# A change to a kernel

A Trainium2 kernel in Tile. Each change is traced through the code before it is run; then its result is given, and at the end why.

## The inputs

From the reference program:

~~~python
D_MODEL = 1024
BATCH = 1
SEQ = 256
DEPTH = 1
D_RNN = 1024
N_RNN_BLOCKS = 16
RNN_BLOCK = D_RNN // N_RNN_BLOCKS
CONV_WIDTH = 4
LRU_C = 8.0
N_HEADS = 16
N_KV_HEADS = 4
HEAD_DIM = 64
ROT_DIM = HEAD_DIM // 4
ROPE_THETA = 500000.0
N_IDX_HEADS = 8
IDX_DIM = 64
IDX_ROT_DIM = IDX_DIM // 4
TOPK_MAX = 256
Q_BLOCK = 128
D_FF = -(-8 * D_MODEL // (3 * 256)) * 256
EPS = 1e-6
IN_SPLITS = (D_RNN, D_RNN, N_HEADS * HEAD_DIM, N_KV_HEADS * HEAD_DIM, N_KV_HEADS * HEAD_DIM,
             N_IDX_HEADS * IDX_DIM, IDX_DIM, N_IDX_HEADS, D_MODEL, D_MODEL)
D_IN = sum(IN_SPLITS)
DEPTH_2 = 2
GRID_W = 64
CTX_LEN = 256
ROPE_THETA_2 = 10000.0
A_Q_HEADS = 8
A_KV_HEADS = 2
A_WIDTH = A_Q_HEADS * HEAD_DIM
A_KV_WIDTH = A_KV_HEADS * HEAD_DIM
B_WIDTH = D_MODEL // 2
B_WINDOWS = (2, 4, 8, 16)
B_GROUPS = len(B_WINDOWS)
B_GROUP_W = B_WIDTH // B_GROUPS
EVEN_IN = A_WIDTH + 2 * A_KV_WIDTH + B_WIDTH
EVEN_MIX = A_WIDTH + B_WIDTH
C_Q_HEADS = 16
C_KV_HEADS = 4
WINDOW = 128
def setup_inputs(seed=0):
    out = dict(first_inputs(seed))
    for name, value in second_inputs(seed + 1).items():
        if name != "x":
            out[name + "_2"] = value
    return out
def setup_inputs(seed=0):
    import zlib
    import numpy as np
    out = dict(_drawn_inputs(seed))
    spreads = {}
    factors = {'rg_b_a': 8.0,
     'rg_b_x': 8.0,
     'g_pre_mix_2': 5.108,
     'g_post_mix_2': 4.486,
     'g_pre_ffn_2': 3.269,
     'g_post_ffn_2': 4.762,
     'we_q_gain_2': 8.0,
     'we_k_gain_2': 8.0,
     'we_pool_scale_2': 3.35,
     'wo_sink_2': 8.0}
    for name, (base, spread) in spreads.items():
        noise = np.random.default_rng([zlib.crc32(name.encode()), seed]).standard_normal(out[name].shape)
        drawn = base * np.exp(spread * noise) if base else spread * noise
        out[name] = __import__('jax').numpy.asarray(drawn.astype(out[name].dtype))
    for name, factor in factors.items():
        out[name] = (out[name] * factor).astype(out[name].dtype)
    return out
~~~

## The kernel

This version passes the check below. Parts that the changes do not touch are left out, as marked.

~~~python
import math
from contextlib import ExitStack
import numpy as np
import concourse.bass as bass
import concourse.tile as tile
from concourse import mybir
from concourse._compat import with_exitstack
F32 = mybir.dt.float32
F32R = mybir.dt.float32r
BF = mybir.dt.bfloat16
AF = mybir.ActivationFunctionType
OP = mybir.AluOpType
AX = mybir.AxisListType
P = 128
D = 1024
S = 256
# ... lines 17 to 51 left out
def tile_two_blocks(ctx: ExitStack, tc: tile.TileContext, T, out, dbg=None):
    nc = tc.nc
    PS = bass.MemoryType.PSUM
    cst = ctx.enter_context(tc.tile_pool(name="cst", bufs=1))
    wp = ctx.enter_context(tc.tile_pool(name="wp", bufs=1))
    ap_ = ctx.enter_context(tc.tile_pool(name="act", bufs=1))
    ps = ctx.enter_context(tc.tile_pool(name="ps", bufs=1, space=PS))
    dr = ctx.enter_context(tc.tile_pool(name="dr", bufs=1, space=bass.MemoryType.DRAM))
    def level(pool, n):
        pool.tile([P, n // 4], F32, name="level")
    level(ctx.enter_context(tc.tile_pool(name="lev", bufs=1, side="right")), 96)
    NB = {"M": 2, "D": 4, "F": 2}
    def bank(tag, name="pb"):
        return ps.tile([P, 512], F32, tag=tag, name=name, bufs=NB[tag])
    def dump(name, ap):
        if dbg is not None and name in dbg:
            nc.sync.dma_start(dbg[name], ap)
    def bc_row(src, n, parts=P):
# ... lines 70 to 84 left out
    def columns(name, parts):
        rows = cst.tile([P, P], F32, tag="rows", name=name + "_r")
        nc.vector.memset(rows, 0.0)
        offs, r = [], 0
        for src in parts:
# ... lines 90 to 104 left out
    O_GM, O_GF, O_CW, O_CB, O_BA, O_BX, O_LAM = o1
    class Side:
        def __init__(self):
            self.queue, self.due, self.busy = [], 0.0, False
        def start(self, gen, every):
            self.queue.append((gen, every))
        def tick(self, us):
            if self.busy:
                return
            self.due += us
            while self.queue and self.due >= self.queue[0][1]:
                gen, every = self.queue[0]
                self.due -= every
                self.busy = True
                if next(gen, self) is self:
                    self.queue.pop(0)
                    if not self.queue:
                        self.due = 0.0
                self.busy = False
# ... lines 124 to 130 stand in the diff
    wpool = {"m": wp}
    apool = {"m": ap_}
    def after(ins, prev):
        tc.add_manual_dep(ins.ins, prev.ins.name,
                          mybir.DependencyInfo(mybir.DependencyClass.NoSync, mybir.DependencyReason.DATA),
                          reason="order")
    ahead, held = [], {s: [] for s in "mf"}
    def wraw(src, a, b, s):
        raw = wpool[s].tile([P, CH[s]], F32, tag=s + "raw", name=s + "raw", bufs=RAWB[s])
        nc.sync.dma_start(raw[:, :a * b].rearrange("p (a b) -> p a b", a=a), src)
        return raw
    def wload(src, a, b, s):
        pool = wpool[s]
        fl = a * b
        assert fl <= CH[s]
        raw = ahead.pop(0) if ahead else wraw(src, a, b, s)
        hi = pool.tile([P, CH[s]], F32R, tag=s + "hi", name=s + "hi", bufs=HLB[s])
        lo = pool.tile([P, CH[s]], F32R, tag=s + "lo", name=s + "lo", bufs=HLB[s])
        ins = split(hi[:, :fl], lo[:, :fl], raw[:, :fl])
        if held[s]:
            for one, two in zip(ins, held[s].pop(0)):
                if two is not None:
                    after(one, two)
        return (hi[:, :fl].rearrange("p (a b) -> p a b", a=a),
                lo[:, :fl].rearrange("p (a b) -> p a b", a=a))
    def wview(W, k0, kn, c0, n):
        return W[k0 * P:(k0 + kn) * P, c0:c0 + n].rearrange("(k p) n -> p k n", p=P)
    def wcols(W, c0, n, s, kstep=None, k0=0, k1=8):
        kstep = kstep or CH[s] // n
        res = []
        while k0 < k1:
            kn = min(kstep, k1 - k0)
            hi, lo = wload(wview(W, k0, kn, c0, n), kn, n, s)
            res += [(hi[:, k], lo[:, k]) for k in range(kn)]
# ... lines 165 to 171 stand in the diff
                wh, wl = w[k]
                nc.tensor.matmul(dst, wh, xh[:, k], start=(k == 0), stop=False)
                nc.tensor.matmul(dst, wh, xl[:, k], start=False, stop=False)
                ins = nc.tensor.matmul(dst, wl, xh[:, k], start=False, stop=(k == 7))
        return ins
    def prod_w(W, c0, xh, xl, s, tag):
        pb = bank(tag).rearrange("p (t n) -> p t n", t=2)
        for t in range(2):
            prod_w1(W, c0 + t * P, [(xh, xl, pb[:, t])], s)
        return pb
    def mm_x(dst, xh_k, xl_k, wh, wl, first, last):
        nc.tensor.matmul(dst, xh_k, wh, start=first, stop=False)
# ... lines 184 to 190 stand in the diff
            k1 = min(k0 + step, 8)
            w = wcols(W, c0, n, s, step, k0, k1)
            for i in range(2):
                for k in range(k0, k1):
                    mm_x(dst[i], xh[:, k, i * P:(i + 1) * P], xl[:, k, i * P:(i + 1) * P],
                         w[k - k0][0], w[k - k0][1], k == 0, k == 7)
        return dst
    def evac2(dst, src):
        for i in range(2):
            nc.scalar.activation(dst[:, i], src[i], AF.Copy)
    def late_room(pool, n):
        return lambda dt, name: pool.tile([P, D], dt, tag="late", name=name, bufs=2 * n + 1)
    class Late:
        def __init__(self, src, room):
            self.shape, self.room = dict(a=src.shape[1], b=src.shape[2]), room
            self.raw = room(F32, "traw")
            nc.sync.dma_start(self.raw.rearrange("p (a b) -> p a b", **self.shape), src)
        def split(self):
            self.parts = [self.room(F32R, "t" + j) for j in "hl"]
            for ins in split(*self.parts, self.raw):
                tc.keep_in_program_order(ins)
            self.parts = [t.rearrange("p (a b) -> p a b", **self.shape) for t in self.parts]
            return self.parts
    def lead(W, c0, rooms):
        return [Late(wview(W, 4 * j, 4, c0, 256), rooms[j]) for j in range(2)]
    class Down:
        def __init__(self, W, nk, more=0):
            self.W, self.nk, self.n = W, nk, 0
            self.y, self.tail, self.more, self.kept = None, [], more, []
        def keep(self, k, room):
            self.kept.append(Late(self.W[k * P:(k + 1) * P, None, :], room))
        def mms(self, i, hs, n, w, hk, lk):
            for h in hs:
                mm_x(self.y[i][h], hk[:, i * P:(i + 1) * P], lk[:, i * P:(i + 1) * P],
                     w[0][:, 0, h * 512:(h + 1) * 512], w[1][:, 0, h * 512:(h + 1) * 512],
                     n == 0, n == self.nk - 1)
# ... lines 227 to 233 stand in the diff
                w = wload(self.W[k * P:(k + 1) * P, :].rearrange("p (a n) -> p a n", a=1), 1, D, "m")
            one = (self.n, w, hk, lk)
            self.n += 1
            if self.n > self.nk - 3 - self.more:
                self.tail.append(one)
            else:
                for i in range(2):
                    self.mms(i, range(2), *one)
            if self.n == self.nk:
                for i in range(2):
                    for one in self.tail[:-2]:
                        self.mms(i, range(2), *one)
                    for h in range(2):
                        for one in self.tail[-2:]:
                            self.mms(i, (h,), *one)
    def split(hi, lo, src):
        return (nc.scalar.activation(hi, src, AF.Copy),
                nc.vector.tensor_sub(lo, src, hi.bitcast(F32)))
    def rstd_of(pieces, junk, n, fac, s):
        acc = cst.tile([P, 2], F32, tag=s + "acc", name="acc", bufs=3)
        for j, a in enumerate(pieces):
            nc.scalar.activation(junk[:, :a.shape[-1]], a, AF.Square, accum_out=acc[:, j:j + 1])
        ms = cst.tile([P, 1], F32, tag=s + "ms", name="ms", bufs=3)
        if len(pieces) == 2:
            sm = cst.tile([P, 1], F32, tag=s + "sm", name="sm", bufs=3)
            nc.vector.tensor_add(sm, acc[:, 0:1], acc[:, 1:2])
        else:
            sm = acc[:, 0:1]
        nc.vector.tensor_scalar(ms, sm, 1.0 / n, EPS / (fac * fac), OP.mult, OP.add)
        rs = cst.tile([P, 1], F32, tag=s + "rs", name="rs", bufs=3)
        nc.gpsimd.tensor_tensor(rs, ms, mhalf[:, :1], op=OP.pow)
        return rs
# ... lines 266 to 272 stand in the diff
        for c4 in range(2):
            pb = bank(tag).rearrange("p (c n) -> p c n", c=4)
            for c in range(4):
                ins = nc.tensor.transpose(pb[:, c], t[:, (4 * c4 + c) * P:(4 * c4 + c + 1) * P], ident)
                if prev is not None:
# ... lines 278 to 284 stand in the diff
                    nc.scalar.activation(f[:, c], pb[:, c], AF.Identity,
                                         bias=0.0 if B is None else B[:, k:k + 1], scale=A[:, k:k + 1])
                elif B is None:
                    nc.vector.tensor_scalar(f[:, c], pb[:, c], A[:, k:k + 1], None, OP.mult)
                else:
                    nc.vector.tensor_scalar(f[:, c], pb[:, c], A[:, k:k + 1], B[:, k:k + 1],
                                            OP.mult, OP.add)
            last = split(xh[:, cs, ii], xl[:, cs, ii], f)
        return last
    def norm_T(src, A, B, s, tag):
        xh, xl = wide(s, "xT")
        if s == "f":
            t2 = apool[s].tile([P, 2, D], F32, tag="ftmp", name="xn2")
        for i in range(2):
            t = t2[:, i] if s == "f" else ap_.tile([P, D], F32, tag="mtmp", name="xn", bufs=2)
            norm_tile(src[:, i], i, A, B, s, tag, xh, xl, t)
        return xh, xl
    def post_tile(y, fac, G, xi, s, t, junk):
        rs = rstd_of(y, junk, D, fac, s)
        for h in range(2):
            sl = slice(h * 512, (h + 1) * 512)
            nc.vector.tensor_mul(t[h], y[h], G[:, sl])
        for h in range(2):
            sl = slice(h * 512, (h + 1) * 512)
            nc.vector.scalar_tensor_tensor(xi[:, sl], t[h], rs, xi[:, sl], OP.mult, OP.add)
    def post_norm_f(yc, fac, G, xt):
        for i in range(2):
# ... lines 312 to 318 stand in the diff
        for i in range(2):
# ... lines 320 to 326 stand in the diff
            held["m"].extend([last] * hold)
            return xh, xl
    def gain_row(src, name, s="m"):
        g = apool[s].tile([P, D], F32, tag=s + "G", name=name, bufs=1)
        nc.sync.dma_start(g, bc_row(src, D))
        return g
    def swiglu(t, pb):
        nc.scalar.activation(t, pb[:, 0], AF.Tanh, scale=0.5)
        nc.vector.scalar_tensor_tensor(t, t, 1.0, pb[:, 0], OP.add, OP.mult)
        nc.vector.tensor_mul(t, t, pb[:, 1])
    def ffn_main(xh, xl, Wg, g0, Wu, u0, Wd, more=None, first=(None, None), rows=None):
        dn = Down(Wd, 22)
        prev, c0 = [], 0
        with ExitStack() as fx:
            fp = fx.enter_context(tc.tile_pool(name="ffn", bufs=1, side="right"))
            def hidden(c, t):
                hh = fp.tile([P, S], F32R, tag="fh", name="fh", bufs=3)
                hl = fp.tile([P, S], F32R, tag="fl", name="fl", bufs=3)
                split(hh, hl, t)
                return c, hh, hl
            if rows is not None:
                prev = [hidden(c, t) for c, t in enumerate(rows(fp))]
                c0 = 2
            for c in range(c0, 23):
                cur = []
                if c < 22:
                    pb = bank("M").rearrange("p (t n) -> p t n", t=2)
                    io = [(xh, xl, pb)]
                    w = first[:2] if c == 0 else (None, None)
                    if more is not None:
                        po = first[2] if c == 0 else bank("F").rearrange("p (t n) -> p t n", t=2)
                        if c:
                            io.insert(0, (more[0], more[1], po))
                    prod_w1(Wg, g0 + c * P, [(a, b, d[:, 0]) for a, b, d in io], "m", w[0])
                    prod_w1(Wu, u0 + c * P, [(a, b, d[:, 1]) for a, b, d in io], "m", w[1])
                    t = fp.tile([P, S], F32, tag="ft", name="ft", bufs=2)
                    swiglu(t, pb)
                    if more is not None:
                        swiglu(more[2][:, c], po)
                    cur = [hidden(c, t)]
                for one in prev:
# ... lines 368 to 373 stand in the diff
            ii = slice(i * P, (i + 1) * P)
            for t in range(2):
                for k in range(8):
                    wh, wl = ws[t][k // 4].parts
                    ins = mm_x(pbs[i][:, t], xh[:, k, ii], xl[:, k, ii], wh[:, k % 4], wl[:, k % 4],
                               k == 0, k == 7)
            return ins
        xh, xl = boundary(y, fac, G, A, B, hold, lambda a, b: part(a, b, 0))
        part(xh, xl, 1)
        def rows(fp):
            pt = bank("F").rearrange("p (c n) -> p c n", c=2)
            for i in range(2):
                t = fp.tile([P, S], F32, tag="ft", name="ft", bufs=2)
                swiglu(t, pbs[i])
                for c in range(2):
                    nc.tensor.transpose(pt[:, c, i * P:(i + 1) * P], t[:, c * P:(c + 1) * P], ident)
            return [pt[:, c] for c in range(2)]
        return xh, xl, rows
    def rope_partial(bp, v, h, i):
        a = v[:, :, 0:16]
        t1 = bp.tile([P, 8, 16], F32, tag="rp1", name="rp1", bufs=2)
        t2 = bp.tile([P, 8, 16], F32, tag="rp2", name="rp2", bufs=2)
        cb = rope1[:, i, 0][:, None, :].to_broadcast([P, h, 16])
        s1 = rope1[:, i, 1, 0:8][:, None, :].to_broadcast([P, h, 8])
        s2 = rope1[:, i, 1, 8:16][:, None, :].to_broadcast([P, h, 8])
        nc.vector.tensor_mul(t1[:, :h], a, cb)
# ... lines 400 to 445 stand in the diff
                            ins = nc.vector.tensor_scalar(acc[:, r_], raw, col, None, OP.mult)
                        else:
                            ins = nc.vector.scalar_tensor_tensor(acc[:, r_], raw, col, acc[:, r_],
# ... lines 449 to 459 stand in the diff
                nc.vector.tensor_mul(gr[o:o + 64], bm[o:o + 64], gp[o:o + 64])
                for j in range(2):
                    nc.sync.dma_start(gd[:, b - 1, j * 512:(j + 1) * 512],
                                      gr[o + 32 * j:o + 32 * j + 2])
            pt = bank("F").rearrange("p (n m) -> p n m", n=4)
            for n in range(4):
                nc.tensor.transpose(pt[:, n], bm[:, n * P:(n + 1) * P], ident)
            for r_ in range(2):
# ... lines 468 to 473 stand in the diff
                nc.vector.scalar_tensor_tensor(A[:, f_], modT[:, r_, 24 * f_ + 8:24 * f_ + 16], 1.0,
                                               v2[:, og + 8 * l:og + 8 * l + 8], OP.add, OP.mult)
            res.append([(A[:, f_], modT[:, r_, 24 * f_:24 * f_ + 8], gd[r_, f_]) for f_ in range(2)])
    mods = [[], []]
    W = T["w_in"][0]
    ahead += [wraw(wview(W, k, min(3, 8 - k), 3584, 292), min(3, 8 - k), 292, "m") for k in (0, 3, 6)]
    xh, xl = norm_T(x, vc[:, O_GM:O_GM + 8], None, "m", "D")
    v2, o2 = columns("v2", [T["g_pre_mix_2"].rearrange("l (r p) -> (l r) p", p=P),
                            T["g_pre_ffn_2"].rearrange("l (r p) -> (l r) p", p=P),
                            vrows(T["we_pool_scale_2"][0]), vrows(T["c_2"][0]), vrows(T["c_ctx_2"])])
    O_PM, O_PF, O_PS, O_C, O_CC = o2
    assert O_CC == O_C + 8
    sil = cst.tile([P, 16], F32, name="sil")
    nc.scalar.activation(sil, v2[:, O_C:O_C + 16], AF.Tanh, scale=0.5)
    nc.vector.scalar_tensor_tensor(sil, sil, 1.0, v2[:, O_C:O_C + 16], OP.add, OP.mult)
    sst = cst.tile([P, 8, 32], F32, name="sst")
    nc.vector.memset(sst, 0.0)
# ... lines 491 to 497 stand in the diff
    with ExitStack() as bx:
        bp = bx.enter_context(tc.tile_pool(name="b1", bufs=1, side="right"))
        lam = vc[:, O_LAM:O_LAM + 8]
        sp = [bp.tile([P, 8], F32, name=f"sp{j}") for j in range(5)]
        nc.vector.tensor_scalar(sp[0], lam, -1.0, None, OP.mult)
        nc.vector.tensor_tensor(sp[1], lam, sp[0], op=OP.min)
        nc.scalar.activation(sp[2], sp[1], AF.Exp)
        nc.vector.tensor_scalar_add(sp[3], sp[2], 2.0)
        nc.vector.reciprocal(sp[3], sp[3])
# ... lines 507 to 514 left out
        nc.vector.scalar_tensor_tensor(sp[0], sp[4], 2.0, sp[0], OP.mult, OP.add)
# ... lines 516 to 566 left out
        pb = bank("M")
# ... lines 568 to 606 left out
        qT = ba.tile([P, 8, S], F32, tag="qT", name="qT")
        pk = prod_x(W, 3072, 256, xh, xl, "m", "D")
        kd = bp.tile([P, 2, 4, 2, 64], F32, tag="e4", name="kd")
# ... lines 610 to 686 left out
        for b4 in range(2):
# ... lines 688 to 690 left out
            e4 = bp.tile([P, 4, S], F32, tag="e4", name="e4")
            for c2 in range(2):
                px = prod_w(W, (b4 * 2 + c2) * 256, xh, xl, "m", "M")
                for t in range(2):
# ... lines 695 to 712 left out
                    nc.scalar.activation(a4[:, u], ta, AF.Exp, bias=nsp4[:, c:c + 1],
                                         scale=nsp4[:, c:c + 1])
# ... lines 715 to 722 left out
            for c2 in range(2):
                pg = prod_w(W, 1024 + (b4 * 2 + c2) * 256, xh, xl, "m", "M")
                us = slice(2 * c2, 2 * c2 + 2)
# ... lines 726 to 737 left out
    dn = Down(T["w_o"][0], 8, 3)
# ... lines 739 to 741 left out
    mg1 = ba.tile([P, 8, S], F32, tag="qT", name="mg1")
# ... lines 743 to 747 left out
        nc.scalar.activation(tg, pg, AF.Tanh, scale=0.5)
# ... lines 749 to 755 left out
        pb = prod_w(T["w_att_out"][0], c * 256, aTh, aTl, "m", "M")
        tg = ba.tile([P, 2, S], F32, tag="tg", name="tg", bufs=2)
        nc.scalar.activation(tg, pg, AF.Tanh, scale=0.5)
# ... lines 759 to 761 left out
    graw = ba.tile([P, 2 * D], F32, tag="qT", name="graw")
# ... lines 763 to 771 left out
    xh, xl, rows = boundary_ffn(dn.y, 0.5, gpost1, vc[:, O_GF:O_GF + 8], None, 2, (lws[:2], lws[2:]))
# ... lines 773 to 776 left out
    cps, cks, cxs = ExitStack(), ExitStack(), ExitStack()
    cp = cps.enter_context(tc.tile_pool(name="cp", bufs=1))
    ck = cks.enter_context(tc.tile_pool(name="ck", bufs=1))
    cx = cxs.enter_context(tc.tile_pool(name="cx", bufs=1))
# ... lines 781 to 803 left out
    def rope_axial(pool, s, v, h, tb):
        t1 = pool.tile([P, 4, 64], F32, tag=s + "ra", name="ra", bufs=1)[:, :h]
        t2 = pool.tile([P, 4, 64], F32, tag=s + "rb", name="rb", bufs=1)[:, :h]
# ... lines 807 to 815 left out
        ssq = pool.tile([P, 8], F32, tag=s + "hs", name="hs", bufs=2)
# ... lines 817 to 825 left out
    def to_T(src, dst, n, tag, scale=1.0):
# ... lines 827 to 835 left out
    def attend(pool, s, npair, qT, keys, vals, ah, al, tags, mask=None, nsink=None, pb_=2, tb_=2,
# ... lines 837 to 859 left out
                pt = big.tile([P, 2, nk], F32, tag=s + "P", name="Pm", bufs=pb_)
# ... lines 861 to 939 left out
    def even_q(pool, s, xh, xl, rope):
        qT = pool.tile([P, 4, S], F32, tag=s + "qT", name="qTe")
        fin = []
        def finish(qt, c):
            even_fin(pool, s, [qt[:, i].rearrange("p (h d) -> p h d", d=64) for i in range(2)],
                     "we_q_gain_2", rope)
            to_T(lambda t, i: qt[:, i, t * P:(t + 1) * P], qT[:, 2 * c:2 * c + 2], 2, PT_[s], scale=0.125)
# ... lines 947 to 957 left out
    def pool_u(pool, s, xh, xl, dtag):
        dT = pool.tile([P, 4, S], F32, tag=dtag[0], name="dT", bufs=dtag[1])
        E = 8
        for c in range(2):
            pu = prod_w(T["we_in_2"][0], 768 + c * 256, xh, xl, s, PT_[s])
            yield
            for t in range(2):
# ... lines 965 to 968 left out
                u = pool.tile([P, S + 2 * E], F32, tag=s + "P", name="up", bufs=2)
# ... lines 970 to 972 left out
                prev, lo, hi = u, 0, S + 2 * E
                step = 0
                ww = 1
                while ww < w:
                    a_, b_ = (1, 0) if ww == 1 else (ww // 2, ww // 2)
                    lo, hi = lo + a_, hi - b_
                    nx = pool.tile([P, S + 2 * E], F32, tag=s + "PT", name="us", bufs=2)
                    nc.vector.tensor_add(nx[:, lo:hi], prev[:, lo - a_:hi - a_], prev[:, lo + b_:hi + b_])
                    prev = nx
# ... lines 982 to 1015 left out
    vale = lambda kvt: (lambda k, kv: kvt[:, k, 128 + kv * 64:192 + kv * 64])
    valo = lambda v: (lambda k, kv: v[:, k, kv * 64:kv * 64 + 64])
    def down_f(W, nk, part, yc):
        for h in range(2):
            bk = [bank("F") for i in range(2)]
            for k in range(nk):
                wh, wl = wload(W[k * P:(k + 1) * P, h * 512:(h + 1) * 512]
                               .rearrange("p (a n) -> p a n", a=1), 1, 512, "f")
                hk, lk = part(k)
                for i in range(2):
                    mm_x(bk[i], hk[:, i * P:(i + 1) * P], lk[:, i * P:(i + 1) * P], wh[:, 0], wl[:, 0],
                         k == 0, k == nk - 1)
            for i in range(2):
                nc.scalar.activation(yc[:, i, h * 512:(h + 1) * 512], bk[i], AF.Copy)
    def gain_f(src):
        g = cp.tile([P, D], F32, tag="fxTl", name="fG")
        nc.sync.dma_start(g, bc_row(src, D))
        return g
    wpl = ck.tile([P, 4, P], F32, name="wpl")
    nc.sync.dma_start(wpl, T["we_pool_2"][0].rearrange("g c d -> c g d"))
    kTc = [ck.tile([P, 2, S], F32R, name=f"kTc{j}") for j in range(2)]
    kvc = ck.tile([P, 2, S], F32, name="kvc")
# ... lines 1038 to 1043 stand in the diff
        qTc = yield from even_q(cx, "f", ch, cl, False)
        yield
        dTc = yield from pool_u(cx, "f", ch, cl, ("fdT", 1))
        yield
        cah, cal = wide("f", "ca")
        pool_y("f", dTc, wpl, cah, cal)
        yield
        yield from attend(cx, "f", 4, qTc, [kTc], [vale(kvc)], cah, cal, ("F", "F", "F"))
        res += [cah, cal]
    def run(gen):
        try:
            while True:
# ... lines 1056 to 1066 stand in the diff
    (Am, Bm, Gm), (Af, Bf, Gf) = mods[0][RX]
# ... lines 1068 to 1073 stand in the diff
    kvx = mp.tile([P, 2, S], F32, name="kvx")
    dT = run(pool_u(mp, "m", xh, xl, ("mP", 2)))
    run(even_kv(mp, "m", xh, xl, True, kTx, kvx))
# ... lines 1077 to 1087 stand in the diff
    Wf = T["w_ffn_in_2"][0]
    first = []
    def ctx_first(xh, xl):
        po = bank("F").rearrange("p (t n) -> p t n", t=2)
        first.extend([wcols(Wf, 0, P, "m"), wcols(Wf, 2816, P, "m"), po])
        side.busy = True
        for t in range(2):
# ... lines 1095 to 1114 stand in the diff
    l1 = ExitStack()
    mp = l1.enter_context(tc.tile_pool(name="l1", bufs=1, side="right"))
    level(mp, 64)
    def hid_part(k):
        hh = hp.tile([P, S], F32R, tag="chh", name="chh", bufs=2)
        hl = hp.tile([P, S], F32R, tag="chl", name="chl", bufs=2)
        split(hh, hl, hid[:, k])
        return hh, hl
    yc = cp.tile([P, 2, D], F32, tag="ftmp", name="yc")
    down_f(T["w_ffn_out_2"][0], 22, hid_part, yc)
    post_norm_f(yc, 0.5, gain_f(Gfc), xc_)
    (Amc, Bmc, _), _ = mods[1][RC]
    ch, cl = norm_T(xc_, Amc, Bmc, "f", "F")
    kTc1, vc1 = odd_kv(hp, "f", ch, cl, False, mp, "fP")
    nsk = mp.tile([P, 16], F32, name="nsk")
    nc.sync.dma_start(nsk, bc_row(T["wo_sink_2"][0], 16))
    nc.vector.tensor_scalar_mul(nsk, nsk, -1.0)
    kTx, vx = odd_kv(mp, "m", xh, xl, True, mp, "mqt")
    qT = mp.tile([P, 8, S], F32, name="qTo")
    cps.close()
    Wf = T["w_ffn_in_2"][1]
    room = late_room(l1.enter_context(tc.tile_pool(name="l1w", bufs=1, side="right")), 6)
    lbs = ExitStack()
    lb = lbs.enter_context(tc.tile_pool(name="l1b", bufs=1))
    ah, al = wide("m", "a1")
# ... lines 1140 to 1150 left out
    dn = Down(T["wo_out_2"][0], 8, 2)
# ... lines 1152 to 1162 left out
    xh, xl, rows = boundary_ffn(dn.y, 1.0, gain_row(Gm, "gm1"), Af, Bf, 2, (lws[:2], lws[2:]))
# ... lines 1164 to 1176 left out
def kernel(**inputs):
# ... lines 1178 to 1185 left out
    arrays, T = {}, {}
    for n, a in host.items():
        arrays[f"in_{n}_dram"] = a
        T[n] = nc.dram_tensor(f"in_{n}_dram", a.shape, mybir.dt.from_np(a.dtype),
# ... lines 1190 to 1195 left out
~~~

## The check

Each version is built for the chip and then run in the instruction-level simulator with its race detector on. The run must end, and the outputs must be finite and agree with the reference within bounds. A version can fail by a data race, a semaphore race, a deadlock, NaN or inf, wrong values, a read of memory that it has not written, or a refusal by the build. The simulator fills memory that was never written with NaN and refuses most reads of bytes that still belong to an earlier tile. Tile gives a tile its slot at its first write; tiles of one tag take their slots in the order in which the code first writes them, while other ready work may be reordered; a deadlock over slots is found when the kernel is built. The race detector takes semaphore waits and drains, with what follows from them, as order. Queue order serves between TensorE's matmuls and transposes, except in the row-tile case below; on another engine it does not order a compute instruction's write after an earlier compute instruction's read, whatever the distance. It also counts as data races, when nothing orders them, two engines on one PSUM bank and 32-partition quadrant, reads included; two matmuls from different row tiles of one tiling mode into one bank and quadrant; and two Pool instructions in which different Q7 cores both read or both write the same 16 partitions, the cores being counted from each operand's start partition. A wait on an engine's compute instruction covers its earlier compute instructions. Most reads of SBUF or PSUM bytes last written under another tensor's name are refused, padding included.

## Change 1, to the kernel above

~~~diff
--- before.py
+++ after.py
@@ -124,7 +124,10 @@
         def finish(self):
             self.tick(1e9)
             self.due = 0.0
-    side = Side()
+    side, side2 = Side(), Side()
+    def tick(us):
+        side.tick(us)
+        side2.tick(us)
     RAWB = {"m": 3, "f": 4}
     HLB = {"m": 3, "f": 3}
     CH = {"m": 1024, "f": 512}
@@ -165,7 +168,7 @@
             k0 += kn
         return res
     def prod_w1(W, c0, io, s, w=None):
-        side.tick(2.6 * len(io) if s == "m" else 0.0)
+        tick(2.6 * len(io) if s == "m" else 0.0)
         w = w or wcols(W, c0, P, s)
         for xh, xl, dst in io:
             for k in range(8):
@@ -184,7 +187,7 @@
         nc.tensor.matmul(dst, xh_k, wl, start=False, stop=False)
         return nc.tensor.matmul(dst, xl_k, wh, start=False, stop=last)
     def prod_x(W, c0, n, xh, xl, s, tag):
-        side.tick(5.2 * n / 256 if s == "m" else 0.0)
+        tick(5.2 * n / 256 if s == "m" else 0.0)
         dst = [bank(tag)[:, :n] for i in range(2)]
         step = CH[s] // n
         for k0 in range(0, 8, step):
@@ -227,7 +230,7 @@
         def step(self, k, hk, lk):
             if self.y is None:
                 self.y = [[bank("D") for _ in range(2)] for _ in range(2)]
-            side.tick(2.6)
+            tick(2.6)
             if self.nk - 3 - self.more <= self.n < self.nk - 3:
                 w = self.kept.pop(0).split()
             else:
@@ -266,7 +269,7 @@
     def wide(s, name):
         return (apool[s].tile([P, 8, S], F32R, tag=s + "xTh", name=name + "h"),
                 apool[s].tile([P, 8, S], F32R, tag=s + "xTl", name=name + "l"))
-    def norm_tile(src, i, A, B, s, tag, xh, xl, t, prev=None):
+    def norm_tile(src, i, A, B, s, tag, xh, xl, t, prev=None, keep=None):
         rs = rstd_of([src], t, D, 1.0, s)
         nc.vector.tensor_scalar_mul(t, src, rs)
         ii = slice(i * P, (i + 1) * P)
@@ -278,7 +281,10 @@
                     after(ins, prev)
                     prev = None
             cs = slice(4 * c4, 4 * c4 + 4)
-            f = cst.tile([P, 4, P], F32, tag=s + "mod", name="mod", bufs=2 if s == "m" else 1)
+            if keep is not None:
+                f = keep[c4][:, :, ii]
+            else:
+                f = cst.tile([P, 4, P], F32, tag=s + "mod", name="mod", bufs=2 if s == "m" else 1)
             for c in range(4):
                 k = 4 * c4 + c
                 if c % 2:
@@ -312,7 +318,7 @@
             y = [yc[:, i, h * 512:(h + 1) * 512] for h in range(2)]
             junk = cst.tile([P, 2 * S], F32, tag="fmod", name="fjunk", bufs=1)
             post_tile(y, fac, G, xt[:, i], "f", y, junk)
-    def boundary(y, fac, G, A=None, B=None, hold=0, fill=None):
+    def boundary(y, fac, G, A=None, B=None, hold=0, fill=None, keep=None):
         if A is not None:
             xh, xl = wide("m", "xT")
         prev = None
@@ -320,7 +326,7 @@
             xn = ap_.tile([P, D], F32, tag="mtmp", name="xn", bufs=2)
             post_tile(y[i], fac, G, x[:, i], "m", y[i], xn)
             if A is not None:
-                last = norm_tile(x[:, i], i, A, B, "m", "D", xh, xl, xn, prev)
+                last = norm_tile(x[:, i], i, A, B, "m", "D", xh, xl, xn, prev, keep)
                 if i == 0 and fill is not None:
                     prev = fill(xh, xl)
         if A is not None:
@@ -368,6 +374,111 @@
                     dn.step(*one)
                 prev = cur
         return dn.y
+    def sums_of_inputs(ch, cl, keep, rooms, mp):
+        lo, hi = slice(0, 4), slice(4, 8)
+        f = lambda a: a.bitcast(F32)
+        t3 = mp.tile([P, 4, S], F32, tag="mP", name="t3", bufs=2)
+        nc.vector.tensor_sub(t3, f(ch[:, hi]), f(ch[:, lo]))
+        u = mp.tile([P, 4, S], F32, tag="mP", name="u3", bufs=2)
+        nc.vector.tensor_sub(u, f(cl[:, hi]), f(cl[:, lo]))
+        nc.vector.tensor_add(t3, t3, u)
+        split(*rooms[2], t3)
+        yield
+        t2 = t3
+        nc.vector.tensor_add(t2, t3, keep[0])
+        split(*rooms[1], t2)
+        nc.gpsimd.tensor_tensor(u, f(ch[:, lo]), keep[0], op=OP.subtract)
+        nc.gpsimd.tensor_tensor(u, u, f(cl[:, lo]), op=OP.add)
+        nc.gpsimd.tensor_tensor(keep[1], keep[1], t2, op=OP.subtract)
+        split(*rooms[0], u)
+        h4, l4 = rooms[3]
+        nc.scalar.activation(h4, keep[1], AF.Copy)
+        for j in range(2):
+            js = slice(2 * j, 2 * j + 2)
+            nc.vector.tensor_sub(l4[j], keep[1][:, js], h4[:, js].bitcast(F32))
+        yield
+    def ffn_pair(xh, xl, ch, cl, sums, W, Wd, first, hid):
+        dn = Down(Wd, 22)
+        def parts(h, l):
+            return [(h[:, k], l[:, k]) for k in range(4)]
+        t1, t2, t3 = [parts(*r) for r in sums[:3]]
+        t4 = [(sums[3][0][:, k], sums[3][1][k // 2][:, k % 2]) for k in range(4)]
+        x0, x1 = [parts(xh[:, 4 * j:4 * j + 4], xl[:, 4 * j:4 * j + 4]) for j in range(2)]
+        c1 = parts(ch[:, 4:8], cl[:, 4:8])
+        with ExitStack() as fx:
+            fp = fx.enter_context(tc.tile_pool(name="ffn", bufs=1, side="right"))
+            def hidden(c, t):
+                hh = fp.tile([P, S], F32R, tag="fh", name="fh", bufs=3)
+                hl = fp.tile([P, S], F32R, tag="fl", name="fl", bufs=3)
+                split(hh, hl, t)
+                return c, hh, hl
+            def halves(s, *src):
+                hi = wpool[s].tile([P, CH[s]], F32R, tag=s + "hi", name=s + "hi", bufs=HLB[s])
+                lo = wpool[s].tile([P, CH[s]], F32R, tag=s + "lo", name=s + "lo", bufs=HLB[s])
+                res = []
+                for j, a in enumerate(src):
+                    o = slice(512 * j, 512 * j + 512)
+                    split(hi[:, o], lo[:, o], a)
+                    res.append(parts(hi[:, o].rearrange("p (a b) -> p a b", a=4),
+                                     lo[:, o].rearrange("p (a b) -> p a b", a=4)))
+                return res
+            def product(dst, w, b, fresh=True):
+                for k in range(4):
+                    (wh, wl), (bh, bl) = w[k], b[k]
+                    nc.tensor.matmul(dst, wh, bh, start=fresh and k == 0, stop=False, skip_group_check=True)
+                    nc.tensor.matmul(dst, wh, bl, start=False, stop=False, skip_group_check=True)
+                    nc.tensor.matmul(dst, wl, bh, start=False, stop=(k == 3), skip_group_check=True)
+            def swiglu2(t, g, u):
+                nc.scalar.activation(t, g, AF.Tanh, scale=0.5)
+                nc.vector.scalar_tensor_tensor(t, t, 1.0, g, OP.add, OP.mult)
+                nc.vector.tensor_mul(t, t, u)
+            pb = bank("M").rearrange("p (t n) -> p t n", t=2)
+            for t in range(2):
+                prod_w1(W, 2816 * t, [(xh, xl, pb[:, t])], "m", first[t])
+            t = fp.tile([P, S], F32, tag="ft", name="ft", bufs=2)
+            swiglu(t, pb)
+            swiglu(hid[:, 0], first[2])
+            prev = hidden(0, t)
+            for c in range(1, 22):
+                tick(9.1)
+                g = wraw(wview(W, 0, 8, c * P, P), 8, P, "m")
+                u = wraw(wview(W, 0, 8, 2816 + c * P, P), 8, P, "m")
+                g0, g1, u0, u1 = g[:, :512], g[:, 512:], u[:, :512], u[:, 512:]
+                s1, s2, s4 = [wpool["f"].tile([P, 512], F32, tag="fraw", name="fs", bufs=RAWB["f"])
+                              for j in range(3)]
+                nc.gpsimd.tensor_tensor(s1, u0, u1, op=OP.add)
+                nc.gpsimd.tensor_tensor(s2, s1, g0, op=OP.subtract)
+                nc.gpsimd.tensor_tensor(u0, g0, u0, op=OP.subtract)
+                nc.gpsimd.tensor_tensor(s4, g1, s2, op=OP.subtract)
+                b1, b2, b3 = [bank("MF"[(c + j) % 2])[:, :S] for j in range(3)]
+                wg0, ws2 = halves("m", g0, s2)
+                product(b1, wg0, x0)
+                product(b2, ws2, t2)
+                e1 = fp.tile([P, S], F32, tag="e1", name="e1", bufs=2)
+                nc.scalar.activation(e1, b1, AF.Copy)
+                e2 = fp.tile([P, S], F32, tag="e2", name="e2")
+                nc.vector.tensor_add(e2, b2, e1)
+                ws3, wg1 = halves("m", u0, g1)
+                product(b3, ws3, t3)
+                product(b1, wg1, x1, False)
+                ws1, = halves("f", s1)
+                product(b2, ws1, t1, False)
+                e4 = fp.tile([P, S], F32, tag="e4", name="e4")
+                nc.vector.tensor_add(e4, b2, e1)
+                nc.vector.tensor_add(e4, b3, e4)
+                dn.step(*prev)
+                wu1, = halves("f", u1)
+                product(b3, wu1, t4, False)
+                ws4, = halves("f", s4)
+                product(b2, ws4, c1, False)
+                nc.vector.tensor_add(e2, b3, e2)
+                nc.vector.tensor_add(e1, b2, e1)
+                t = fp.tile([P, S], F32, tag="ft", name="ft", bufs=2)
+                swiglu2(t, b1, e2)
+                prev = hidden(c, t)
+                swiglu2(hid[:, c], e1, e4)
+            dn.step(*prev)
+        return dn.y
     def boundary_ffn(y, fac, G, A, B, hold, ws):
         pbs = [bank("M").rearrange("p (t n) -> p t n", t=2) for i in range(2)]
         def part(xh, xl, i):
@@ -400,46 +511,60 @@
         nc.vector.tensor_mul(t2[:, :h, 0:8], v[:, :, 8:16], s1)
         nc.vector.tensor_mul(t2[:, :h, 8:16], v[:, :, 0:8], s2)
         nc.vector.tensor_add(a, t1[:, :h], t2[:, :h])
-    def modulation(l, wmp, res, accs=None):
-        modT = cst.tile([P, 2, 48], F32, name=f"modT{l}")
+    kept = {}
+    def modulation(l, wmp, res, accs=None, bs=(0, 1, 2), nraw=4, step=8):
+        if l not in kept:
+            kept[l] = (cst.tile([P, 2, 48], F32, name=f"modT{l}"), dr.tile([2, 2, D], F32, name=f"gd{l}"))
+        modT, gd = kept[l]
         gp = wmp.tile([P, 512], F32, tag="gp", name="gp")
         nc.gpsimd.memset(gp, 0.0)
         bt, gt = T["b_mod_2"], (T["g_post_mix_2"], T["g_post_ffn_2"])
         for j in range(4):
             nc.sync.dma_start(gp[32 * j:32 * j + 2],
                               bc_row(gt[j // 2][l, (j % 2) * 512:(j % 2) * 512 + 512], 512, 2))
-        gd = dr.tile([2, 2, D], F32, name=f"gd{l}")
         if accs is not None:
-            pick = wmp.tile([P, 64], F32, name="pick")[:, :33]
+            pick = cp.tile([P, 64], F32, name="pick")[:, :33]
             nc.vector.memset(pick, 0.0)
             nc.vector.memset(pick[:, 1:2], 1.0)
         Wm = T["w_mod_2"][l]
-        for b in range(3):
+        for b in bs:
             bm = wmp.tile([P, 512], F32, tag="bm", name="bm")
             nc.gpsimd.memset(bm, 0.0)
             for j in range(4):
                 o = b * 2048 + j * 512
                 nc.sync.dma_start(bm[32 * j:32 * j + 2], bc_row(bt[l, o:o + 512], 512, 2))
-            pb = bank("F")
             for h in range(2):
+                hs = slice(h * 256, (h + 1) * 256)
+                vec = accs is not None
+                def load(k):
+                    raw = wmp.tile([P, 4, 256], F32, tag="wraw", name="wraw", bufs=nraw)
+                    nc.sync.dma_start(raw, Wm[k * P:(k + 1) * P, b * 2048:(b + 1) * 2048]
+                                      .rearrange("p (j n) -> p j n", j=4)[:, :, hs])
+                    return raw
                 def rows(lhs, rhs, first, last):
                     for q in range(4):
-                        ins = nc.tensor.matmul(pb[32 * q:32 * q + 32, h * 256:(h + 1) * 256], lhs, rhs[:, q],
+                        ins = nc.tensor.matmul(pb[32 * q:32 * q + 32, hs], lhs, rhs[:, q],
                                                start=first, stop=last, tile_position=(0, 32 * q),
                                                skip_group_check=True)
                         if vec:
                             tc.keep_in_program_order(ins)
-                vec = accs is not None and b + h > 0
-                if vec:
-                    acc = accs()
+                def add():
+                    nc.vector.tensor_add(bm[:, hs], bm[:, hs], pb[:, hs])
+                if not vec:
+                    for k in range(0, 8, step):
+                        if step < 8:
+                            raws = [load(k + j) for j in range(step)]
+                            yield
+                        pb = bank("F")
+                        for j in range(step):
+                            rows(sst[:, k + j], raws[j] if step < 8 else load(k + j), j == 0, j == step - 1)
+                            if step == 8:
+                                yield
+                        add()
+                    continue
+                acc = accs()
                 for k in range(8):
-                    raw = wmp.tile([P, 4, 256], F32, tag="wraw", name="wraw", bufs=2 if accs else 4)
-                    nc.sync.dma_start(raw, Wm[k * P:(k + 1) * P, b * 2048:(b + 1) * 2048]
-                                      .rearrange("p (j n) -> p j n", j=4)[:, :, h * 256:(h + 1) * 256])
-                    if not vec:
-                        rows(sst[:, k], raw, k == 0, k == 7)
-                        yield
-                        continue
+                    raw = load(k)
                     for r_ in range(2):
                         col = sst[:, k, r_:r_ + 1]
                         if k == 0:
@@ -449,11 +574,11 @@
                                                                  OP.mult, OP.add)
                         tc.keep_in_program_order(ins)
                     yield
-                if vec:
-                    yield
-                    for r_ in range(2):
-                        rows(pick[:, 1 - r_:33 - r_], acc[:, r_], r_ == 0, r_ == 1)
-            nc.vector.tensor_add(bm, bm, pb)
+                yield
+                pb = bank("F")
+                for r_ in range(2):
+                    rows(pick[:, 1 - r_:33 - r_], acc[:, r_], r_ == 0, r_ == 1)
+                add()
             if b >= 1:
                 o = 0 if b == 1 else 64
                 gr = wmp.tile([P, 512], F32, tag="gr", name="gr")
@@ -468,6 +593,8 @@
                 nc.scalar.activation(
                     modT[:, r_, b * 16:(b + 1) * 16].rearrange("p (j n) -> p n j", n=4),
                     pt.rearrange("p n (j m) -> p n j m", j=4)[:, :, :, r_], AF.Copy)
+        if 2 not in bs:
+            return
         for r_ in range(2):
             A = cst.tile([P, 2, 8], F32, name=f"A{l}{r_}")
             for f_, og in ((0, O_PM), (1, O_PF)):
@@ -491,7 +618,8 @@
     nc.vector.tensor_scalar_mul(sst[:, :, 0:2].rearrange("p k r -> p r k"),
                                 sil.rearrange("p (r k) -> p r k", r=2), 0.5)
     wmx = ExitStack()
-    side.start(modulation(0, wmx.enter_context(tc.tile_pool(name="wm", bufs=1, side="right")), mods[0]), 4.2)
+    wm = wmx.enter_context(tc.tile_pool(name="wm", bufs=1, side="right"))
+    side.start(modulation(0, wm, mods[0]), 4.2)
     side.tick(8.4)
     bax = ExitStack()
     ba = bax.enter_context(tc.tile_pool(name="b1a", bufs=1, side="right"))
@@ -1038,6 +1166,7 @@
     def ctx_project(res):
         (Amc, Bmc, _), _ = mods[0][RC]
         ch, cl = norm_T(xc_, Amc, Bmc, "f", "F")
+        begun.append(1)
         yield
         yield from even_kv(cx, "f", ch, cl, False, kTc, kvc)
         yield
@@ -1056,11 +1185,17 @@
                 next(gen)
         except StopIteration as e:
             return e.value
-    cres = []
+    cres, begun = [], []
     side.start(ctx_project(cres), 9.5)
+    def second(acc):
+        while not begun:
+            yield
+        yield from modulation(1, wm, mods[1], acc, (0,))
+    side2.start(second(lambda: cp.tile([P, 2, 4, 256], F32, tag="ftmp", name="acc")), 6)
     y = ffn_main(xh, xl, T["w_ffn_gate"][0], 0, T["w_ffn_up"][0], 0, T["w_ffn_down"][0], rows=rows)
     gpost2 = gain_row(T["norm_ffn_post"][0], "gpost2")
     side.finish()
+    side2.finish()
     wmx.close()
     cxs.close()
     cah, cal = cres
@@ -1068,6 +1203,9 @@
     (_, _, Gmc), (Afc, Bfc, Gfc) = mods[0][RC]
     xh, xl = boundary(y, 0.5, gpost2, Am, Bm, hold=1)
     dump("x2", x)
+    wm1 = ExitStack()
+    side.start(modulation(1, wm1.enter_context(tc.tile_pool(name="wm1", bufs=1, side="right")), mods[1],
+                          None, (1, 2), 2, 2), 4)
     l0 = ExitStack()
     mp = l0.enter_context(tc.tile_pool(name="l0", bufs=1, side="right"))
     kTx = [mp.tile([P, 2, S], F32R, name=f"kTx{j}") for j in range(2)]
@@ -1077,11 +1215,18 @@
     qT = run(even_q(mp, "m", xh, xl, True))
     ah, al = wide("m", "a0")
     pool_y("m", dT, wpl, ah, al)
-    run(attend(mp, "m", 4, qT, [kTx, kTc], [vale(kvx), vale(kvc)], ah, al, ("D", "M", "M")))
+    for _ in attend(mp, "m", 4, qT, [kTx, kTc], [vale(kvx), vale(kvc)], ah, al, ("D", "M", "M")):
+        tick(4)
     yc = cp.tile([P, 2, D], F32, tag="ftmp", name="yc")
     down_f(T["we_out_2"][0], 8, lambda k: (cah[:, k], cal[:, k]), yc)
     post_norm_f(yc, 1.0, gain_f(Gmc), xc_)
     ch, cl = norm_T(xc_, Afc, Bfc, "f", "F")
+    cks.close()
+    keep = [mp.tile([P, 4, S], F32, tag="mPT", name="keep", bufs=2) for j in range(2)]
+    def pair(*ts):
+        return [t.rearrange("p (k n) -> p k n", k=4) for t in ts]
+    r3 = cp.tile([P, 2, D], F32R, tag="ftmp", name="t3p")
+    rooms = [(ch[:, 0:4], cl[:, 0:4]), None, pair(r3[:, 0], r3[:, 1]), None]
     dn = Down(T["we_out_2"][0], 8)
     for k in (4, 5, 6, 7, 0, 1, 2, 3):
         dn.step(k, ah[:, k], al[:, k])
@@ -1095,20 +1240,21 @@
             ins = prod_w1(Wf, 0, [(ch, cl, po[:, t])], "m", first[t])
         side.busy = False
         return ins
-    xh, xl = boundary(dn.y, 1.0, gain_row(Gm, "gm0"), Af, Bf, hold=1, fill=ctx_first)
+    more = sums_of_inputs(ch, cl, keep, rooms, mp)
+    next(more)
+    xh, xl = boundary(dn.y, 1.0, gain_row(Gm, "gm0"), Af, Bf, fill=ctx_first, keep=keep)
+    rooms[1] = pair(*[ap_.tile([P, D], F32R, tag="mtmp", name="t2p", bufs=2) for j in range(2)])
+    rooms[3] = (pair(ap_.tile([P, D], F32R, tag="mG", name="t4h", bufs=1))[0],
+                [cst.tile([P, 2, S], F32R, tag="mmod", name="t4l", bufs=2) for j in range(2)])
+    next(more)
+    side.finish()
     l0.close()
+    wm1.close()
     dump("x3", x)
-    cks.close()
     hp = cps.enter_context(tc.tile_pool(name="hid", bufs=1))
     hid = hp.tile([P, 22, S], F32, name="hid")
-    wm1 = ExitStack()
-    side.start(modulation(1, wm1.enter_context(tc.tile_pool(name="wm1", bufs=1, side="right")), mods[1],
-                          lambda: cp.tile([P, 2, 4, 256], F32, tag="ftmp", name="acc")), 5)
-    y = ffn_main(xh, xl, T["w_ffn_in_2"][0], 0, T["w_ffn_in_2"][0], 2816, T["w_ffn_out_2"][0],
-                 (ch, cl, hid), first)
+    y = ffn_pair(xh, xl, ch, cl, rooms, T["w_ffn_in_2"][0], T["w_ffn_out_2"][0], first, hid)
     Gf0 = gain_row(Gf, "gf0")
-    side.finish()
-    wm1.close()
     (Am, Bm, Gm), (Af, Bf, Gf) = mods[1][RX]
     xh, xl = boundary(y, 0.5, Gf0, Am, Bm, hold=1)
     dump("x4", x)
~~~

### Trace

1. Hunks in order:
   - A second `Side` object and a `tick` that drives both. `prod_w1`, `prod_x` and `Down.step` call it.
   - `norm_tile`/`boundary` gain `keep`, which replaces the `mmod` scratch.
   - New `sums_of_inputs` and `ffn_pair`, using tags `mP`, `fraw`, `mhi/mlo`, `fhi/flo`, `e1`, `e2`, `e4` and banks `M`, `F`, `D`.
   - `modulation` gains `bs`, `nraw`, `step` and the shared dict `kept`. `pick` moves to `cp`, and bank `F` is taken per group.
   - `ctx_project` sets `begun`, and `second` runs block 0 of layer 1 in `wm`.
   - `wm1` opens before `l0`, `attend` ticks, `cks` closes earlier, and `keep`, `r3`, `rooms` appear.
   - `boundary` loses `hold=1`, and `ffn_pair` replaces `ffn_main`.

2. Is the seven-product algebra right? Take A=[[g0,g1],[u0,u1]] and B=[[x0,c0],[x1,c1]]. `t3` = c1-c0. `t2` = t3+keep[0] = c1-c0+x0. `u` = c0-x0 = T1. `keep[1]` becomes x1-T2 = -T4. On the weights, s1=u0+u1, s2=s1-g0, the overwritten `u0`=g0-u0, and s4=g1-s2.

3. Accumulations follow. `e1`=g0x0=P1 and `e2`=P6+P1. b1 becomes P1+g1x1, the gate for x. b2 becomes P6+P5, so `e4`=b2+e1 and then +b3 (P7) gives the up for ctx. b3 adds u1(-T4), so `e2`=P1+P6+P7-P4, the up for x. b2 adds s4c1, so `e1`=P1+P6+P5+P3, the gate for ctx. `swiglu2(t, b1, e2)` and `swiglu2(hid[:, c], e1, e4)` pair them correctly. The values are right, with a modest rounding growth from sums formed in fp32 and split afterwards.

4. Are the operands intact when read? `rooms[0]` is `ch[:, 0:4], cl[:, 0:4]`, overwritten by T1. The readers of c0 are `ctx_first`, the two subs that form `t3`, and the two Pool ops that form `u`, all written earlier, so Tile orders the overwrite after them. `c1 = parts(ch[:, 4:8], ...)` is never overwritten. `first[2]` already holds the ctx product for c=0.

5. `keep[c4][:, :, ii]` has shape [128,4,128]. i=0 and i=1 together fill both [128,4,256] tiles before `next(more)` resumes. `x0` and `x1` come from `xh`, which is still written by `split`.

6. Do the borrowed slots collide?
   - `r3` takes `ftmp` after `xn2`, and the next user, `yc`, comes after `ffn_pair`.
   - `t2p` takes both `mtmp`, next used by the boundary after the pair.
   - `t4h` takes `mG` after `gm0`; `Gf0` is requested only after the pair.
   - `t4l` takes two `mmod` slots of 512 words, the size of `mod`.
   - `t3`, `u` and `keep` sit in `l0` and are consumed before `l0.close()`. None is read later.

7. PSUM in `ffn_pair`. c=1 takes F,M,F; c=2 takes M,F,M; c=21 takes F,M,F. At c=1 the F tiles are `po`, b1, b3, and b3 needs `po` read by `swiglu(hid[:, 0], first[2])`, which stands earlier. At c=2, b1 reuses `pb` and b3 reuses the old b2. Every releasing read stands earlier in the code. D holds four for `dn.y`. Eight banks in all.

8. Written bits: `start=fresh and k == 0` clears once per bank. The later product with `fresh=False` finds columns 0..255 set and adds, as the Trainium skill's PSUM page describes for a matmul without `first_mm`. Each bank carries one group only. Reads by ACT and DVE between the groups leave the bits alone, and Tile serialises a same-bank pair.

9. Weight slots, where `Down` keeps a tail. With nk=22, n=20,21,22 are held, each a `mhi` slot of three. k=19 is taken at c=20. At c=21 two `halves("m")` use the other two and free them by their products, k=20 takes one, and the last step takes the other. `fh` has three buffers for hidden 19, 20, 21: exactly enough. `mraw` has three slots for g, u and the down weight. `fraw` needs three of four, and `fhi` three of three. No cycle follows.

10. Operand legality: each DVE add has one PSUM input, the Pool ops touch SBUF only and start at partition 0, and matmul operands are F32R halves of [128,128] and [128,256]. `halves("f", s1)` uses columns 0..511 of a 512-wide tile. In bounds.

11. `modulation` with `step=2`: two loads fill both `wraw`, then a yield, then bank F, 2x4 matmuls with start at j=0, and an add of `pb[:, hs]` into `bm`. Four trips sum k=0..7. Only `hs` is read, and the four quadrant writes cover all 128 partitions. These are column tiles of one row tile. `kept` keeps `modT` columns 0..15 from `second` for the later (1,2) call, and `if 2 not in bs: return` delays the gains. `side.finish()` precedes the use of `mods[1]`.

12. Can layers 0 and 1 mix in `wm`? `second` yields until `begun`, set after `norm_T` on `mods[0]`, so modulation 0 has ended. Its `acc` takes `ftmp` after `xn2`. `side2.finish()` precedes `wmx.close()`. Its `gp` is loaded without a reader, which harms nothing.

13. Could `second` meet a full F tag? `ctx_project` works in F with two slots. `pool_u` yields holding one, `pu`, which leaves one for `second`. `second` takes F after its yield and frees it with `add()`. Whether `attend` or `even_kv` yields with both held is in lines left out; the rows carry `keep_in_program_order`, so that stays the residual deadlock risk. A nested `tick(0.0)` from ctx code adds nothing to `side2.due`, which is below 6 by then.

14. In layer 0 of the second part, modulation holds no F bank over a yield. `po` from `ctx_first` holds one and `side.finish()` cycles through the other. `side.busy` blocks ticks inside `ctx_first`.

15. Pools: right side is `wm1` then `l0`, closed `l0` then `wm1`. Left side, `cks` closes above `cp` after its last reader `attend`, then `hid` opens. The space total cannot be formed; `wm1` adds about 14 KiB (wraw 8, gp, bm and gr 2 each) to the `l0` stage, and `ffn_pair` loses `wm1` while gaining 4 KiB of `e` tiles.

16. Dropping `hold=1` removes only an ordering hint; data dependencies stay with Tile.

17. Weighing: no certain fault appears. The riskiest new access is the T1 overwrite of `ch`/`cl`, closed by the readers that precede `split(*rooms[0], u)`. What remains is unseen space and the F-bank holds at yields. The forecast is a pass.

Verdict before the run: it passes the check (chance of passing: 77 in 100).

### Result

The version passed the check. It also gave the right result on a Trainium2 chip.

## Why change 1 passed

A near version deadlocked:

~~~text
DeadlockException: Deadlock detected!
Tile up_5622 (needed by I-5623, InstMemset from kernel.py::1099) is waiting for a slot of tag 'fP' of pool 'cx' (bufs=2); all of that tag's slots are held by up_5394, up_5404.
Tile xn2_4181 (needed by I-4183, InstActivation from kernel.py::258) is waiting for a slot of tag 'ftmp' of pool 'cp' (bufs=1); all of that tag's slots are held by acc_4064.
Tile fhi_4393 (needed by I-4395, InstActivation from kernel.py::253) is waiting for a slot of tag 'fhi' (without tag= or offset=, a tile's tag is its name) of pool 'cp' (bufs=3); all of that tag's slots are held by fhi_4339, fhi_4357, fhi_4375.
[cut]
~~~

From that version to this one:

~~~diff
--- before.py
+++ after.py
@@ -451,6 +451,5 @@
                 nc.gpsimd.tensor_tensor(u0, g0, u0, op=OP.subtract)
                 nc.gpsimd.tensor_tensor(s4, g1, s2, op=OP.subtract)
-                pb, pc = bank("M"), bank("F")
-                b1, b2, b3 = pb[:, :S], pb[:, S:], pc[:, :S]
+                b1, b2, b3 = [bank("MF"[(c + j) % 2])[:, :S] for j in range(3)]
                 wg0, ws2 = halves("m", g0, s2)
                 product(b1, wg0, x0)
@@ -1168,4 +1167,5 @@
         (Amc, Bmc, _), _ = mods[0][RC]
         ch, cl = norm_T(xc_, Amc, Bmc, "f", "F")
+        begun.append(1)
         yield
         yield from even_kv(cx, "f", ch, cl, False, kTc, kvc)
@@ -1186,8 +1186,8 @@
         except StopIteration as e:
             return e.value
-    cres = []
+    cres, begun = [], []
     side.start(ctx_project(cres), 9.5)
     def second(acc):
-        while len(mods[0]) < 2:
+        while not begun:
             yield
         yield from modulation(1, wm, mods[1], acc, (0,))
~~~

The tightest place is the single `ftmp` slot of pool `cp`. `norm_T` needs it for `xn2` in `ctx_project`, and `second` needs it for `acc`. `norm_T` has no yield, so all of its instructions are written within one resumption. `begun.append(1)` stands right after it, and `while not begun: yield` keeps `acc` from being first written before that point. The next `ftmp` user, `yc`, comes after `side2.finish()`.

The near version waited on `len(mods[0]) < 2`. That ends as soon as modulation 0 has filled its results, which can be before `norm_T` is written. The message shows that order: `xn2_4181` waits for `ftmp`, held by `acc_4064`.

Why `acc` could not be released is not printed, so this part is likely. Its last readers are the `pick` matmuls, which stand after later yields and write a tile of bank tag F. Tiles of one tag are first written in code order, so that tile follows the F tiles of the transposes in `norm_T`, and those need `xn2`. The waits on `up_5622` and `fhi_4393` are likely the same stall further on.

The rules are that a tile gets its slot at its first write and that tiles of one tag keep code order. They come from the stated check; the message supplies the slot and its holder. The near version gave no program, so nothing of it reached a chip.

The trace in hindsight. The forecast was right. Step 12 decided it: `begun` is set after `norm_T`, and `acc` "takes `ftmp` after `xn2`". It did not say that the opposite order would deadlock. Step 17 ranked the overwrite of `ch`/`cl` above this slot.

The bank orders F,M,F and M,F,M, the three held `mhi` slots, 14 KiB for `wm1` and 4 KiB for the `e` tiles recount correctly.

Step 13 left open, because of left-out lines, whether `attend` or `even_kv` yields with both F banks held. Step 15 could form no space total. The successful build shows for this version that no deadlock came of the first and that the pools fit, and the separate chip run settles its result there.

To carry over. When two interleaved generators share a tag with `bufs=1`, check that one has written its whole use of the tile before the other's first write. If the holder's last readers depend on what the other still has to write, a start condition that is meant to prevent the deadlock must mark that point, not merely that the input data is ready.
